# A change to a kernel

A Trainium2 kernel in Tile for eight cores. Each change is traced through the code before it is run; then its result is given, and at the end why.

## The inputs

From the reference program:

~~~python
D_MODEL = 1024
BATCH = 1
SEQ = 256
DEPTH = 2
CHUNK = 64
Q_BLOCK = 128
RMS_EPS = 1e-6
LRU_WIDTH = D_MODEL // 2
LRU_BLOCKS = 8
LRU_BLOCK_DIM = LRU_WIDTH // LRU_BLOCKS
CONV_WIDTH = 4
LRU_C = 8.0
MLSTM_WIDTH = D_MODEL // 2
MLSTM_HEADS = 4
MLSTM_HEAD_DIM = MLSTM_WIDTH // MLSTM_HEADS
AB_IN_COLS = 2 * LRU_WIDTH + 4 * MLSTM_WIDTH + 2 * MLSTM_HEADS
AB_OUT_WIDTH = LRU_WIDTH + MLSTM_WIDTH
DIFF_HEADS = 8
DIFF_V_DIM = D_MODEL // DIFF_HEADS
DIFF_QK_DIM = DIFF_V_DIM // 2
DIFF_WIDTH = DIFF_HEADS * DIFF_V_DIM
N_GROUPS = 4
EXPERTS_PER_GROUP = 8
N_EXPERTS = N_GROUPS * EXPERTS_PER_GROUP
TOP_K = 2
EXPERT_FF = D_MODEL // 2
N_AB_LAYERS = (DEPTH + 1) // 2
N_DIFF_LAYERS = DEPTH // 2
kernel_name = 'chunk_causal_hybrid_rglru_mlstm_diffattn_hmoe'
~~~

The reference program's inputs, by name, type and shape, before any split over the cores:

~~~text
x: bfloat16 [1, 256, 1024]
norm_mix_g: bfloat16 [2, 1024]
norm_ffn_g: bfloat16 [2, 1024]
ab_w_in: bfloat16 [1, 1024, 3080]
ab_w_out: bfloat16 [1, 1024, 1024]
lru_conv_w: bfloat16 [1, 4, 512]
lru_conv_b: bfloat16 [1, 512]
lru_w_r: bfloat16 [1, 8, 64, 64]
lru_b_r: bfloat16 [1, 512]
lru_w_i: bfloat16 [1, 8, 64, 64]
lru_b_i: bfloat16 [1, 512]
lru_lambda: bfloat16 [1, 512]
mlstm_b_i: bfloat16 [1, 4]
mlstm_b_f: bfloat16 [1, 4]
mlstm_norm_g: bfloat16 [1, 4, 128]
diff_w_qkv: bfloat16 [1, 1024, 3072]
diff_w_o: bfloat16 [1, 1024, 1024]
diff_lambda_q1: bfloat16 [1, 64]
diff_lambda_k1: bfloat16 [1, 64]
diff_lambda_q2: bfloat16 [1, 64]
diff_lambda_k2: bfloat16 [1, 64]
diff_norm_g: bfloat16 [1, 8, 128]
moe_w_group: bfloat16 [2, 1024, 4]
moe_b_group: bfloat16 [2, 4]
moe_w_expert: bfloat16 [2, 1024, 32]
moe_b_expert: bfloat16 [2, 32]
moe_w_up: bfloat16 [2, 32, 1024, 1024]
moe_w_down: bfloat16 [2, 32, 512, 1024]
final_norm_g: bfloat16 [1024]
~~~

## The kernel

This version passes the check below. Parts that the changes do not touch are left out, as marked.

~~~python
import math
import numpy as np
import ml_dtypes
import concourse.bass as bass
from concourse import mybir
BF = mybir.dt.bfloat16
F32 = mybir.dt.float32
AF = mybir.ActivationFunctionType
ALU = mybir.AluOpType
AX = mybir.AxisListType
G8 = [list(range(8))]
EPS = 1e-6
BIG = 1e30
CAP = 48
DEPTH = 5
X3 = ("core_a", "core_b", "hbm")
X2 = ("core_a", "core_b")
def input_shard_spec():
    return {
        "ab_w_out": (None, None, X3),
        "lru_conv_w": (None, None, X3),
        "lru_conv_b": (None, X3),
        "lru_w_r": (None, X3, None, None),
        "lru_b_r": (None, X3),
        "lru_w_i": (None, X3, None, None),
        "lru_b_i": (None, X3),
        "lru_lambda": (None, X3),
        "mlstm_b_i": (None, X2),
        "mlstm_b_f": (None, X2),
        "mlstm_norm_g": (None, X2, "hbm"),
        "diff_w_o": (None, None, X3),
        "diff_norm_g": (None, X3, None),
        "moe_w_up": (None, X3, None, None),
        "moe_w_down": (None, X3, None, None),
        "final_norm_g": (X3,),
    }
SHARE = {
# ... lines 38 to 45 left out
}
def _consts():
    p = np.arange(128)[:, None]
    f = np.arange(128)[None, :]
    ident = (p == f).astype(np.float32)
# ... lines 51 to 58 left out
    bias = []
# ... lines 60 to 64 left out
def kernel(tc, ins, outs):
    nc = tc.nc
    out = outs[0]
    from contextlib import ExitStack
    with ExitStack() as es:
        sp = es.enter_context(tc.sbuf_pool(name="sb", bufs=1))
        wp = es.enter_context(tc.sbuf_pool(name="wts", bufs=5))
        pp = es.enter_context(tc.psum_pool(name="ps", bufs=4))
        ET = mybir.EngineType
        with tc.manual_schedule(engines={ET.PE, ET.Activation, ET.DVE}):
            _body(tc, nc, ins, out, sp, wp, pp)
def _body(tc, nc, ins, out, sp, wp, pp):
    def T(shape, dt, name, tag=None):
        tag = tag or name
        return sp.tile(shape, dt, name=name, tag=SHARE.get(tag, tag))
    def ps(dt=F32, tag="psb"):
        n = 512 if dt == F32 else 1024
        return pp.tile([128, n], dt, name=tag, tag=tag)
    def py(dt=F32):
        return ps(dt, "psy")
    mm = nc.tensor.matmul
    act = nc.scalar.activation
    V = nc.vector
    ts, tt_, stt = V.tensor_scalar, V.tensor_tensor, V.scalar_tensor_tensor
    cbn, abn = _consts()
    cbd = nc.inline_tensor(cbn, name="constb")
    abd = nc.inline_tensor(abn, name="attbias")
    pid = nc.sync.partition_id()
# ... lines 93 to 95 left out
    LNEXP, EXPT, SILU = "natural_log_exp_and_others", "exp_and_others", "silu_and_others"
    sq_ = nc.sync.dma_start
    gq = nc.gpsimd.dma_start
    aq = nc.scalar.dma_start
    cb = T([128, 576], BF, name="cb")
    ident, tri, ones, mneg, iota = (
        cb[:, 0:128], cb[:, 128:256], cb[:, 256:384], cb[:, 384:512], cb[:, 512:512 + CAP])
# ... lines 103 to 115 left out
    w_vo = w_all[:, 3072:4672].rearrange("p (k c) -> p k c", k=8)
    sq_(out=w_ag[:, :, 0, :], in_=w_in6[:, :, 0, bass.ds(pid * 64, 64)])
    sq_(out=w_vo[:, :, 192:200], in_=w_in[:, :, 3072:3080])
    sq_(out=w_vo[:, :, 0:64], in_=w_in6[:, :, 4, bass.ds(pid * 64, 64)])
    sq_(out=w_vo[:, :, 128:192], in_=w_in6[:, :, 4, bass.ds(hd * 128 + 64 - (pid % 2) * 64, 64)])
    sq_(out=w_vo[:, :, 64:128], in_=w_in6[:, :, 5, bass.ds(pid * 64, 64)])
    sq_(out=w_ag[:, :, 1, :], in_=w_in6[:, :, 1, bass.ds(pid * 64, 64)])
    for s in range(2):
        sq_(out=w_qk[:, :, s, :], in_=w_in6[:, :, 2 + s, bass.ds(hd * 128, 128)])
    rows = T([10, 128], BF, name="rows")
    for r, n, k in ((4, "lru_conv_w", 4), (0, "lru_conv_b", 1), (1, "lru_lambda", 1), (2, "lru_b_r", 1),
                    (3, "lru_b_i", 1)):
        src = ins[n][0] if k == 4 else ins[n][0:1, :]
        gq(out=rows[r:r + k, :].rearrange("r (u c) -> r u c", u=2),
           in_=src.unsqueeze(1).to_broadcast([k, 2, 64]))
    gq(out=rows[8:9, :], in_=ins["diff_norm_g"][0])
    gq(out=rows[9:10, :], in_=ins["final_norm_g"].rearrange("(o c) -> o c", o=1))
    mb = T([128, 2], BF, name="mb")
    gq(out=mb[:, 0:1], in_=ins["mlstm_b_i"][0].partition_broadcast(128))
    gq(out=mb[:, 1:2], in_=ins["mlstm_b_f"][0].partition_broadcast(128))
    w_ri = T([128, 2, 64], BF, name="w_ri")
    for u in range(2):
        gq(out=w_ri[64 * u:64 * u + 64, 0, :], in_=ins["lru_w_r"][0, 0])
        gq(out=w_ri[64 * u:64 * u + 64, 1, :], in_=ins["lru_w_i"][0, 0])
    mg_row = T([128, 64], BF, name="mg_row")
    gq(out=mg_row[:], in_=ins["mlstm_norm_g"][0, 0].partition_broadcast(128))
    rb = T([128, 2, 36], BF, name="rb")
    gq(out=rb[:, :, 0:4], in_=ins["moe_b_group"].rearrange("l c -> (l c)").partition_broadcast(128).rearrange(
        "p (l c) -> p l c", l=2))
    gq(out=rb[:, :, 4:36], in_=ins["moe_b_expert"].rearrange("l c -> (l c)").partition_broadcast(128).rearrange(
        "p (l c) -> p l c", l=2))
    lq = T([128, 4, 64], BF, name="lq")
    for i, n in enumerate(["diff_lambda_q1", "diff_lambda_k1", "diff_lambda_q2", "diff_lambda_k2"]):
        gq(out=lq[:, i, :], in_=ins[n][0].partition_broadcast(128))
    xo = T([128, 2, 128], BF, name="xo")
    sq_(out=xo[:], in_=ins["x"][0].rearrange("(a p) d -> p a d", p=128)[:, :, bass.ds(pid * 128, 128)])
    wr = T([128, 2, 36], BF, name="wr")
    sq_(out=wr[:, :, 0:4], in_=ins["moe_w_group"][:, bass.ds(pid * 128, 128), :].rearrange("l p c -> p l c"))
    sq_(out=wr[:, :, 4:36], in_=ins["moe_w_expert"][:, bass.ds(pid * 128, 128), :].rearrange("l p c -> p l c"))
    w_out = T([128, 8, 128], BF, name="w_out")
    wo_v = ins["ab_w_out"][0].rearrange("(s r p) d -> s p r d", s=2, p=64)
    for s in range(2):
        sq_(out=w_out[64 * s:64 * s + 64, :, :], in_=wo_v[s])
    abias = T([128, 384], BF, name="abias")
    w_o = T([128, 8, 128], BF, name="w_o")
    wup, wdn = {}, {}
    paced = []
    def pload(dst, src):
        i = nc.sync.dma_start(out=dst, in_=src)
        if len(paced) >= DEPTH:
            tc.add_manual_dep(i.ins, paced[-DEPTH].ins.name, mybir.DependencyInfo(
                mybir.DependencyClass.Sync, mybir.DependencyReason.DATA), reason="pace")
        paced.append(i)
    def load_pair(l, q):
        es = (2 * q, 2 * q + 1)
        for e in es:
            wup[l, e] = wp.tile([128, 8, 1024], BF, name="wup", tag="wup")
            wdn[l, e] = wp.tile([128, 4, 1024], BF, name="wdn", tag="wdn")
            u = ins["moe_w_up"][l, e].rearrange("(k p) f -> p k f", p=128)
            for k in range(8):
                pload(wup[l, e][:, k, :], u[:, k, :])
        for k in range(4):
            for e in es:
                d = ins["moe_w_down"][l, e].rearrange("(k p) f -> p k f", p=128)
                pload(wdn[l, e][:, k, :], d[:, k, :])
    for q in range(2):
        load_pair(0, q)
    w_qkv = T([128, 8, 3, 128], BF, name="w_qkv")
    pload(abias[:], abd[bass.ds(pid, 1)].rearrange("o p k -> (o p) k"))
    wq_v = ins["diff_w_qkv"][0].rearrange("(k p) (s c) -> p k s c", p=128, c=1024)
    for s in range(3):
        for k in range(0, 8, 4):
            pload(w_qkv[:, k:k + 4, s, :], wq_v[:, k:k + 4, s, bass.ds(pid * 128, 128)])
    pload(w_o[:], ins["diff_w_o"][0].rearrange("(r p) d -> p r d", p=128))
    def warm(n):
        p = ps()
        for _ in range(n):
            mm(p[:], lhsT=ident, rhs=cb[:, 0:512], start=True, stop=True)
    one_c = T([128, 1], F32, name="one_c")
    V.memset(one_c[:], 1.0)
# ... lines 196 to 206 left out
    PG = T([128, 2, 4, 64], BF, name="PG")
# ... lines 208 to 214 left out
    stt(junk2[:], xt[:, 1, :], 1.0, xt[:, 1, :], ALU.mult, ALU.mult, accum_out=ssx[:, 1:2])
    def rstd(dst, src, n):
        act(dst, src, AF.Ln, bias=eps_c[:], scale=1.0 / n)
        act(dst, dst, AF.Exp, scale=-0.5)
# ... lines 219 to 228 left out
    identf, trif, onesf = cf[:, 0:128], cf[:, 128:256], cf[:, 256:384]
    xnT = T([128, 8, 256], BF, name="xnT")
    ptr = [py(BF), py(BF)]
    for a in range(2):
        for k in range(8):
            nc.tensor.transpose(ptr[k // 4][:, (k % 4) * 256 + a * 128:(k % 4) * 256 + a * 128 + 128],
                                xn[:, a, k * 128:k * 128 + 128], ident)
    for k in range(8):
        src = ptr[k // 4][:, (k % 4) * 256:(k % 4) * 256 + 256]
        if k % 2 == 0:
            act(xnT[:, k, :], src, AF.Copy, scale=gT[:, k:k + 1])
        else:
            ts(xnT[:, k, :], src, gT[:, k:k + 1], None, ALU.mult)
    pf = T([128, 10], F32, name="pf")
    p = ps(BF)
    nc.tensor.transpose(p[:, 0:10], rows[:], ident[0:10, 0:10])
    V.tensor_copy(pf[:], p[:, 0:10])
    lsl = T([128, 4], F32, name="lsl")
    ts(lsl[:, 0:1], pf[:, 1:2], 0.0, None, ALU.min)
    stt(lsl[:, 1:2], lsl[:, 0:1], 2.0, pf[:, 1:2], ALU.mult, ALU.subtract)
    act(lsl[:, 2:3], lsl[:, 1:2], AF.Exp)
    act(lsl[:, 2:3], lsl[:, 2:3], AF.Ln, bias=one_c[:])
    tt_(lsl[:, 3:4], lsl[:, 0:1], lsl[:, 2:3], ALU.subtract)
    l4 = T([128, 1], F32, name="l4")
    ts(l4[:], lsl[:, 3:4], 4.0, None, ALU.mult)
    hb = T([128, 2], F32, name="hb")
    ts(hb[:], pf[:, 2:4], 0.5, None, ALU.mult)
# ... lines 256 to 308 left out
    gel = T([128, 128], F32, name="gel")
    def ri_act(g):
        for u, pr_ in ((0, p_ri), (64, p_ri2)):
            act(t_ri[u:u + 64, g * 128:g * 128 + 128], pr_[u:u + 64, g * 128:g * 128 + 128], AF.Tanh,
                bias=hb[u:u + 64, g:g + 1], scale=0.5)
# ... lines 314 to 317 left out
    p_qk = py()
# ... lines 319 to 396 left out
    yT = T([128, 256], BF, name="yT0")
# ... lines 398 to 404 left out
    for a in range(2):
        stt(yb[:, a, :], p_n[:, a * 256:a * 256 + 64], dn[:, a:a + 1], og[:, a, :], ALU.mult, ALU.mult)
    hown = T([128, 256], F32, name="h0own")
    p = ps(BF)
    for a in range(2):
        nc.tensor.transpose(p[:, a * 128:a * 128 + 128], xo[:, a, :], ident)
    act(hown[:], p[:, 0:256], AF.Copy)
    p_y = ps(BF)
    for a in range(2):
        nc.tensor.transpose(p_y[0:64, a * 128:a * 128 + 128], yb[:, a, :], ident)
    act(yT[64:128, :], p_y[0:64, 0:256], AF.Copy)
    g_own = T([128, 3], F32, name="g_own")
    wrf = T([128, 2, 36], F32, name="wrf")
    dgn = T([128, 3, 128], F32, name="dgn")
    for l in range(2):
        V.tensor_copy(g_own[:, l:l + 1], gT[:, bass.ds(pidv + (16 + 8 * l), 1)])
    V.tensor_copy(g_own[:, 2:3], gT[:, bass.ds(pidv + 8, 1)])
    for l in range(2):
        ts(wrf[:, l, :], wr[:, l, :], g_own[:, l:l + 1], None, ALU.mult)
        ts(dgn[:, l, :], identf, g_own[:, l:l + 1], None, ALU.mult)
    ts(dgn[:, 2, :], identf, pf[:, 9:10], None, ALU.mult)
    def gather(dst, src, pat, nm):
        with tc.collective(replica_groups=G8, shared_outs=[dst], sems=1, stream=nm) as cc:
            (r,) = cc.sems
            inc = cc.remote_dma_broadcast_einops(dst, src, remote_sem=r, repeat=pat)
            cc.wait_inc(r, inc, acquire=[dst])
    def alltoall(dst, src, nm):
        with tc.collective(replica_groups=G8, shared_outs=[dst], sems=1, stream=nm) as cc:
            (r,) = cc.sems
            inc = cc.remote_dma_broadcast_einops(dst, src, remote_sem=r, rearrange="R p S f -> S p R f")
            cc.wait_inc(r, inc, acquire=[dst])
    def out_proj(l, yT, w, hprev):
        yall = T([128, 8, 256], BF, name=f"yall{l}", tag="yall")
        gather(yall[:], yT[:], "R p f -> S p R f", f"y{l}")
        warm(8)
        p = ps()
        for r in range(8):
            mm(p[:, 0:256], lhsT=w[:, r, :], rhs=yall[:, r, :], start=r == 0, stop=r == 7)
        h = T([128, 256], F32, name=f"hmix{l}")
        for a in range(2):
            c = slice(a * 128, a * 128 + 128)
            tt_(h[:, c], p[:, c], hprev[:, c], ALU.add)
        return h
    def moe(l, h):
        snd = T([128, 202], F32, name=f"snd{l}", tag="snd")
        hq = T([128, 256], F32, name=f"hq{l}", tag="hq")
        p = ps()
        p2 = ps()
        for a in range(2):
            act(hq[:, a * 128:a * 128 + 128], h[:, a * 128:a * 128 + 128], AF.Square)
        for a in range(2):
            mm(p2[:, a * 37:a * 37 + 36], lhsT=h[:, a * 128:a * 128 + 128], rhs=wrf[:, l, :],
               start=True, stop=True)
            mm(p[:, a * 128:a * 128 + 128], lhsT=h[:, a * 128:a * 128 + 128], rhs=dgn[:, l, :],
               start=True, stop=True)
        for a in range(2):
            mm(p2[:, a * 37 + 36:a * 37 + 37], lhsT=hq[:, a * 128:a * 128 + 128], rhs=onesf[:, 0:1],
               start=True, stop=True)
        act(snd[:, 0:128].bitcast(BF), p[:, 0:256], AF.Copy)
        V.tensor_copy(snd[:, 128:202], p2[:, 0:74])
        rc = T([128, 8, 202], F32, name=f"rc{l}", tag="rc")
        gather(rc[:], snd[:], "R p f -> S p R f", f"h{l}")
        rcb = rc[:, :, 0:128].bitcast(BF)
        L = T([128, 2, 37], F32, name=f"L{l}")
        V.tensor_reduce(L[:].rearrange("p a f -> p (a f)"),
                        rc[:, :, 128:202].rearrange("p r f -> p f r"), AX.X, ALU.add)
        rs = T([128, 2], F32, name=f"rs{l}")
        rstd(rs[:], L[:, :, 36], 1024)
        lg = T([128, 2, 36], F32, name=f"lg{l}")
        for a in range(2):
            stt(lg[:, a, :], L[:, a, 0:36], rs[:, a:a + 1], rb[:, l, :], ALU.mult, ALU.add)
        gm = T([128, 2], F32, name=f"gm{l}")
        V.tensor_reduce(gm[:], lg[:, :, 0:4], AX.X, ALU.max)
# ... lines 478 to 492 left out
        tt_(mko[:], emo, mx[:, :, 1:2].to_broadcast([128, 2, 4]), ALU.is_ge)
        p = ps()
        mm(p[:, 0:8], lhsT=tri, rhs=mko[:].rearrange("p a e -> p (a e)"), start=True, stop=False)
        mm(p[:, 4:8], lhsT=ones, rhs=mko[:, 0, :], start=False, stop=True)
        ed = T([128, 2, 5], F32, name=f"ed{l}")
        tt_(ed[:, :, 0:4], emo, mx[:, :, 0:1].to_broadcast([128, 2, 4]), ALU.subtract)
        tt_(ed[:, :, 4:5], mx[:, :, 1:2], mx[:, :, 0:1], ALU.subtract)
        rsm = T([128, 2, 4], F32, name=f"rsm{l}")
        tt_(rsm[:], mko[:], rs[:].unsqueeze(2).to_broadcast([128, 2, 4]), ALU.mult)
        act(ed[:], ed[:], AF.Exp)
        act_set(SILU)
        eq = T([128, 2, 4, CAP], BF, name=f"eq{l}", tag="eq")
        P = T([128, 2, 4, CAP], BF, name=f"P{l}", tag="P")
        for a in range(2):
            tt_(eq[:, a], iota.unsqueeze(1).to_broadcast([128, 4, CAP]),
                p[:, a * 4:a * 4 + 4].unsqueeze(2).to_broadcast([128, 4, CAP]), ALU.is_equal)
        for a in range(2):
            tt_(P[:, a], eq[:, a], rsm[:, a].unsqueeze(2).to_broadcast([128, 4, CAP]), ALU.mult)
        xg = T([128, 8, 4 * CAP], BF, name=f"xg{l}", tag="xg")
        W4 = 4 * CAP
# ... lines 513 to 528 left out
        gto = T([128, 2, 4], F32, name=f"gto{l}")
        tt_(gto[:], ed[:, :, 0:4], mko[:], ALU.mult)
        tt_(gto[:], gto[:], es_[:].unsqueeze(2).to_broadcast([128, 2, 4]), ALU.mult)
        for a in range(2):
            tt_(PG[:, a, :, 0:CAP], eq[:, a], gto[:, a].unsqueeze(2).to_broadcast([128, 4, CAP]), ALU.mult)
        S = T([128, 2, 256], BF, name=f"S{l}", tag="S")
        o = T([128, 2, 1024], BF, name=f"o{l}", tag="o")
        yps = [py() for _ in range(4)]
        for q in range(2):
            for e in (2 * q, 2 * q + 1):
                p = ps()
                for k in range(8):
                    for f in range(8):
                        mm(p[:, f * CAP:f * CAP + CAP], lhsT=wup[l, e][:, k, f * 128:f * 128 + 128],
                           rhs=xg[:, k, e * CAP:e * CAP + CAP], start=k + f == 0, stop=k + f == 14)
                n = 4 * CAP
                sl = T([128, n], F32, name=f"sl{l}{e}", tag=f"sl{e}")
                act(sl[:], p[:, 0:n], AF.Silu)
                tt_(hts[e][:, :, 0:CAP], sl[:].rearrange("p (a c) -> p a c", a=4),
                    p[:, n:2 * n].rearrange("p (a c) -> p a c", a=4), ALU.mult)
                if e == 0:
                    pS = ps(BF)
                    for q2 in range(2):
                        for a in range(2):
                            nc.tensor.transpose(pS[:, q2 * 256 + a * 128:q2 * 256 + a * 128 + 128],
                                                PG[:, a, 2 * q2:2 * q2 + 2, :].rearrange("p e c -> p (e c)"), ident)
                    V.tensor_copy(S[:].rearrange("p q t -> p (q t)"), pS[:, 0:512])
            pd = [ps(), ps()]
            for k in range(4):
                for half in range(2):
                    for j in range(2):
                        mm(pd[half][64 * j:64 * j + 64, :], lhsT=hts[2 * q + j][:, k, :],
                           rhs=wdn[l, 2 * q + j][:, k, half * 512:half * 512 + 512], start=k == 0, stop=k == 3)
            act(o[:, q, 0:512], pd[0][:], AF.Copy)
            V.tensor_copy(o[:, q, 512:1024], pd[1][:])
            for d in range(8):
                mm(yps[d // 2][:, (d % 2) * 256:(d % 2) * 256 + 256], lhsT=o[:, q, d * 128:d * 128 + 128],
                   rhs=S[:, q, :], start=q + d % 2 == 0, stop=q + d % 2 == 2)
        ysn = T([128, 8, 256], BF, name=f"ysn{l}", tag="ysn")
        for d2 in range(4):
            dst = ysn[:, 2 * d2:2 * d2 + 2, :].rearrange("p a t -> p (a t)")
            if d2 % 2 == 0:
                act(dst, yps[d2][:], AF.Copy)
            else:
                V.tensor_copy(dst, yps[d2][:])
        act_set(LNEXP)
        yrc = T([128, 8, 256], BF, name=f"yrc{l}", tag="yrc")
        alltoall(yrc[:], ysn[:], f"m{l}")
        warm(8)
        p = ps()
        for r in range(8):
            mm(p[:, 0:256], lhsT=ident, rhs=yrc[:, r, :], start=r == 0, stop=r == 7)
        hn = T([128, 256], F32, name=f"hmoe{l}")
        tt_(hn[:], p[:, 0:256], h[:], ALU.add)
        return hn
    h1 = out_proj(0, yT, w_out, hown)
    li = 0.8 - 0.6 * math.exp(-0.3)
    lam = T([128, 4], F32, name="lam")
    ljunk = T([128, 64], F32, name="ljunk")
    def lam_ops():
        for i in range(2):
            stt(ljunk[:], lq[:, 2 * i, :], 1.0, lq[:, 2 * i + 1, :], ALU.mult, ALU.mult,
                accum_out=lam[:, i:i + 1])
        act(lam[:, 0:2], lam[:, 0:2], AF.Exp)
        tt_(lam[:, 2:3], lam[:, 1:2], lam[:, 0:1], ALU.subtract)
        ts(lam[:, 3:4], lam[:, 2:3], -li, None, ALU.add)
    nlam = lam[:, 3:4]
    gdn = T([128, 1], F32, name="gdn")
    h2 = moe(0, h1)
    for q in range(2):
        load_pair(1, q)
    def ss_cols(h, dst, l):
        hq = T([128, 256], F32, name=f"hqs{l}")
        act(hq[:], h[:], AF.Square)
        p = ps()
        for a in range(2):
            mm(p[:, a:a + 1], lhsT=hq[:, a * 128:a * 128 + 128], rhs=onesf[:, 0:1], start=True, stop=True)
        V.tensor_copy(dst, p[:, 0:2])
    s3 = T([128, 130], F32, name="s3")
    ts(s3[:, 0:128].bitcast(BF), h2[:], g_own[:, 2:3], None, ALU.mult)
    ss_cols(h2, s3[:, 128:130], 0)
    r3 = T([128, 8, 130], F32, name="r3")
    gather(r3[:], s3[:], "R p f -> S p R f", "a1")
    lam_ops()
    ts(gdn[:], pf[:, 8:9], 1.0 - li, None, ALU.mult)
    warm(8)
    r3b = r3[:, :, 0:128].bitcast(BF)
    p_qk = ps()
    for s in range(2):
        for r in range(8):
            mm(p_qk[:, s * 256:s * 256 + 256], lhsT=w_qkv[:, r, s, :], rhs=r3b[:, r, 0:256],
               start=r == 0, stop=r == 7)
    ss3 = T([128, 2], F32, name="ss3")
    V.tensor_reduce(ss3[:], r3[:, :, 128:130].rearrange("p r f -> p f r"), AX.X, ALU.add)
    rs3 = T([128, 2], F32, name="rs3")
    rstd(rs3[:], ss3[:], 1024)
    dg = T([128, 256], F32, name="dg")
    for a in range(2):
        ts(dg[:, a * 128:a * 128 + 128], identf, rs3[:, a:a + 1], None, ALU.mult)
    p_b = ps()
    mm(p_b[:, 0:256], lhsT=onesf, rhs=dg[:], start=True, stop=True)
    p_v = ps()
    for a in range(2):
        for r in range(8):
            mm(p_v[:, a * 128:a * 128 + 128], lhsT=r3b[:, r, a * 128:a * 128 + 128], rhs=w_qkv[:, r, 2, :],
               start=r == 0, stop=r == 7)
    rbc = T([128, 256], F32, name="rbc")
    V.tensor_copy(rbc[:], p_b[:, 0:256])
    q1 = T([128, 256], BF, name="q1")
    k1 = T([128, 256], BF, name="k1")
    vv = T([128, 2, 128], BF, name="vv")
    stt(q1[:], p_qk[:, 0:256], 0.125, rbc[:], ALU.mult, ALU.mult)
    tt_(k1[:], p_qk[:, 256:512], rbc[:], ALU.mult)
    for a in range(2):
        act(vv[:, a, :], p_v[:, a * 128:a * 128 + 128], AF.Copy, scale=rs3[:, a:a + 1])
    nm = T([128, 4], F32, name="nm")
    sm = T([128, 4], F32, name="sm")
    pr = [T([128, 384], BF, name=f"pr{c}") for c in range(2)]
    prT = [T([128, 384], BF, name=f"prT{c}") for c in range(2)]
    segs = [(0, 128), (128, 256)]
    psc = []
    for c in range(2):
        p = py()
        psc.append(p)
        for a in range(2):
            off, n = segs[a]
            mm(p[:, off:off + n], lhsT=q1[64 * c:64 * c + 64, a * 128:a * 128 + 128],
               rhs=k1[64 * c:64 * c + 64, 0:n], start=True, stop=False)
            mm(p[:, off:off + n], lhsT=ident, rhs=abias[:, off:off + n], start=False, stop=True)
    for c in range(2):
        p = psc[c]
        for a in range(2):
            off, n = segs[a]
            i = 2 * a + c
            V.tensor_reduce(nm[:, i:i + 1], p[:, off:off + n], AX.X, ALU.max, negate=True)
            act(pr[c][:, off:off + n], p[:, off:off + n], AF.Exp, bias=nm[:, i:i + 1],
                accum_out=sm[:, i:i + 1])
    p_o = py()
    for c in range(2):
        p = ps(BF)
        for i in range(3):
            nc.tensor.transpose(p[:, i * 128:i * 128 + 128], pr[c][:, i * 128:i * 128 + 128], ident)
        if c == 0:
            V.tensor_copy(prT[c][:], p[:, 0:384])
        else:
            act(prT[c][:, 0:128], p[:, 0:128], AF.Copy)
            V.tensor_copy(prT[c][:, 128:384], p[:, 128:384])
    for c in range(2):
        mm(p_o[:, c * 256:c * 256 + 128], lhsT=prT[c][:, 0:128], rhs=vv[:, 0, :], start=True, stop=True)
        mm(p_o[:, c * 256 + 128:c * 256 + 256], lhsT=prT[c][:, 128:256], rhs=vv[:, 0, :], start=True, stop=False)
        mm(p_o[:, c * 256 + 128:c * 256 + 256], lhsT=prT[c][:, 256:384], rhs=vv[:, 1, :], start=False, stop=True)
    V.reciprocal(sm[:], sm[:])
    ts(sm[:].rearrange("p (a c) -> p a c", a=2)[:, :, 1], sm[:].rearrange("p (a c) -> p a c", a=2)[:, :, 1],
       nlam, None, ALU.mult)
    tmp = T([128, 256], F32, name="dtmp")
    oo = T([128, 256], F32, name="oo")
    osq = T([128, 128], F32, name="osq")
    on = T([128, 256], BF, name="on")
    sso = T([128, 2], F32, name="sso")
    for a in range(2):
        c = slice(a * 128, a * 128 + 128)
        act(tmp[:, c], p_o[:, 256 + a * 128:384 + a * 128], AF.Copy, scale=sm[:, 2 * a + 1:2 * a + 2])
        stt(oo[:, c], p_o[:, c], sm[:, 2 * a:2 * a + 1], tmp[:, c], ALU.mult, ALU.add)
    for a in range(2):
        c = slice(a * 128, a * 128 + 128)
        act(osq[:], oo[:, c], AF.Square, accum_out=sso[:, a:a + 1])
    rstd(sso[:], sso[:], 128)
    for a in range(2):
        c = slice(a * 128, a * 128 + 128)
        ts(on[:, c], oo[:, c], sso[:, a:a + 1], None, ALU.mult)
    p = ps(BF)
    for a in range(2):
        nc.tensor.transpose(p[:, a * 128:a * 128 + 128], on[:, a * 128:a * 128 + 128], ident)
    yT1 = T([128, 256], BF, name="yT1")
    act(yT1[:, 0:128], p[:, 0:128], AF.Copy, scale=gdn[:])
    ts(yT1[:, 128:256], p[:, 128:256], gdn[:], None, ALU.mult)
    h3 = out_proj(1, yT1, w_o, h2)
    h4 = moe(1, h3)
    s6 = T([128, 130], F32, name="s6")
    p = ps()
    for a in range(2):
        mm(p[:, a * 128:a * 128 + 128], lhsT=h4[:, a * 128:a * 128 + 128], rhs=dgn[:, 2, :], start=True, stop=True)
    ss_cols(h4, s6[:, 128:130], 1)
    V.tensor_copy(s6[:, 0:128].bitcast(BF), p[:, 0:256])
    r6 = T([128, 8, 130], F32, name="r6")
    gather(r6[:], s6[:], "R p f -> S p R f", "f")
    r6b = r6[:, :, 0:128].bitcast(BF)
    ss6 = T([128, 2], F32, name="ss6")
    V.tensor_reduce(ss6[:], r6[:, :, 128:130].rearrange("p r f -> p f r"), AX.X, ALU.add)
    rstd(ss6[:], ss6[:], 1024)
    ot = T([128, 2, 8, 128], BF, name="ot")
    act(ot[:, 0], r6b[:, :, 0:128], AF.Copy, scale=ss6[:, 0:1])
    ts(ot[:, 1], r6b[:, :, 128:256], ss6[:, 1:2], None, ALU.mult)
    nc.scalar.dma_start(out=out[0, 0:128, :], in_=ot[:, 0].rearrange("p r d -> p (r d)"))
    nc.sync.dma_start(out=out[0, 128:256, :], in_=ot[:, 1].rearrange("p r d -> p (r d)"))
~~~

## The check

Each version is built for the chip and then run in the instruction-level simulator with its race detector on. The run must end, and the outputs must be finite and agree with the reference within bounds. A version can fail by a data race, a semaphore race, a deadlock, NaN or inf, wrong values, a read of memory that it has not written, or a refusal by the build. The simulator fills memory that was never written with NaN and refuses most reads of bytes that still belong to an earlier tile. Tile gives a tile its slot at its first write; tiles of one tag take their slots in the order in which the code first writes them, while other ready work may be reordered; a deadlock over slots is found when the kernel is built. The race detector takes semaphore waits and drains, with what follows from them, as order. Queue order serves between TensorE's matmuls and transposes, except in the row-tile case below; on another engine it does not order a compute instruction's write after an earlier compute instruction's read, whatever the distance. It also counts as data races, when nothing orders them, two engines on one PSUM bank and 32-partition quadrant, reads included; two matmuls from different row tiles of one tiling mode into one bank and quadrant; and two Pool instructions in which different Q7 cores both read or both write the same 16 partitions, the cores being counted from each operand's start partition. A wait on an engine's compute instruction covers its earlier compute instructions. Most reads of SBUF or PSUM bytes last written under another tensor's name are refused, padding included.

## Change 1, to the kernel above

~~~diff
--- before.py
+++ after.py
@@ -13,6 +13,7 @@
 BIG = 1e30
 CAP = 48
 DEPTH = 5
+N0, N1, N2, N3, N4, N5 = 17, 5, 31, 5, 14, 5
 X3 = ("core_a", "core_b", "hbm")
 X2 = ("core_a", "core_b")
 def input_shard_spec():
@@ -122,14 +123,13 @@
     sq_(out=w_ag[:, :, 1, :], in_=w_in6[:, :, 1, bass.ds(pid * 64, 64)])
     for s in range(2):
         sq_(out=w_qk[:, :, s, :], in_=w_in6[:, :, 2 + s, bass.ds(hd * 128, 128)])
-    rows = T([10, 128], BF, name="rows")
+    rows = T([9, 128], BF, name="rows")
     for r, n, k in ((4, "lru_conv_w", 4), (0, "lru_conv_b", 1), (1, "lru_lambda", 1), (2, "lru_b_r", 1),
                     (3, "lru_b_i", 1)):
         src = ins[n][0] if k == 4 else ins[n][0:1, :]
         gq(out=rows[r:r + k, :].rearrange("r (u c) -> r u c", u=2),
            in_=src.unsqueeze(1).to_broadcast([k, 2, 64]))
     gq(out=rows[8:9, :], in_=ins["diff_norm_g"][0])
-    gq(out=rows[9:10, :], in_=ins["final_norm_g"].rearrange("(o c) -> o c", o=1))
     mb = T([128, 2], BF, name="mb")
     gq(out=mb[:, 0:1], in_=ins["mlstm_b_i"][0].partition_broadcast(128))
     gq(out=mb[:, 1:2], in_=ins["mlstm_b_f"][0].partition_broadcast(128))
@@ -147,6 +147,8 @@
     lq = T([128, 4, 64], BF, name="lq")
     for i, n in enumerate(["diff_lambda_q1", "diff_lambda_k1", "diff_lambda_q2", "diff_lambda_k2"]):
         gq(out=lq[:, i, :], in_=ins[n][0].partition_broadcast(128))
+    fg = T([128, 128], BF, name="fg")
+    gq(out=fg[:], in_=ins["final_norm_g"][0:128].partition_broadcast(128))
     xo = T([128, 2, 128], BF, name="xo")
     sq_(out=xo[:], in_=ins["x"][0].rearrange("(a p) d -> p a d", p=128)[:, :, bass.ds(pid * 128, 128)])
     wr = T([128, 2, 36], BF, name="wr")
@@ -160,12 +162,15 @@
     w_o = T([128, 8, 128], BF, name="w_o")
     wup, wdn = {}, {}
     paced = []
+    def after(i, j):
+        tc.add_manual_dep(i.ins, j.ins.name, mybir.DependencyInfo(
+            mybir.DependencyClass.Sync, mybir.DependencyReason.DATA), reason="pace")
     def pload(dst, src):
         i = nc.sync.dma_start(out=dst, in_=src)
         if len(paced) >= DEPTH:
-            tc.add_manual_dep(i.ins, paced[-DEPTH].ins.name, mybir.DependencyInfo(
-                mybir.DependencyClass.Sync, mybir.DependencyReason.DATA), reason="pace")
+            after(i, paced[-DEPTH])
         paced.append(i)
+        return i
     def load_pair(l, q):
         es = (2 * q, 2 * q + 1)
         for e in es:
@@ -173,20 +178,30 @@
             wdn[l, e] = wp.tile([128, 4, 1024], BF, name="wdn", tag="wdn")
             u = ins["moe_w_up"][l, e].rearrange("(k p) f -> p k f", p=128)
             for k in range(8):
-                pload(wup[l, e][:, k, :], u[:, k, :])
+                yield pload(wup[l, e][:, k, :], u[:, k, :])
         for k in range(4):
             for e in es:
                 d = ins["moe_w_down"][l, e].rearrange("(k p) f -> p k f", p=128)
-                pload(wdn[l, e][:, k, :], d[:, k, :])
-    for q in range(2):
-        load_pair(0, q)
-    w_qkv = T([128, 8, 3, 128], BF, name="w_qkv")
-    pload(abias[:], abd[bass.ds(pid, 1)].rearrange("o p k -> (o p) k"))
-    wq_v = ins["diff_w_qkv"][0].rearrange("(k p) (s c) -> p k s c", p=128, c=1024)
-    for s in range(3):
-        for k in range(0, 8, 4):
-            pload(w_qkv[:, k:k + 4, s, :], wq_v[:, k:k + 4, s, bass.ds(pid * 128, 128)])
-    pload(w_o[:], ins["diff_w_o"][0].rearrange("(r p) d -> p r d", p=128))
+                yield pload(wdn[l, e][:, k, :], d[:, k, :])
+    w_qkv = []
+    def load_all():
+        yield from load_pair(0, 0)
+        yield from load_pair(0, 1)
+        w_qkv.append(T([128, 8, 3, 128], BF, name="w_qkv"))
+        yield pload(abias[:], abd[bass.ds(pid, 1)].rearrange("o p k -> (o p) k"))
+        wq_v = ins["diff_w_qkv"][0].rearrange("(k p) (s c) -> p k s c", p=128, c=1024)
+        for s in range(3):
+            for k in range(0, 8, 4):
+                yield pload(w_qkv[0][:, k:k + 4, s, :], wq_v[:, k:k + 4, s, bass.ds(pid * 128, 128)])
+        yield pload(w_o[:], ins["diff_w_o"][0].rearrange("(r p) d -> p r d", p=128))
+        yield from load_pair(1, 0)
+        yield from load_pair(1, 1)
+    loads = load_all()
+    def stream(n, gate=None):
+        for m, i in zip(range(n), loads):
+            if m == 0 and gate is not None:
+                after(i, gate)
+    stream(N0)
     def warm(n):
         p = ps()
         for _ in range(n):
@@ -239,10 +254,10 @@
             act(xnT[:, k, :], src, AF.Copy, scale=gT[:, k:k + 1])
         else:
             ts(xnT[:, k, :], src, gT[:, k:k + 1], None, ALU.mult)
-    pf = T([128, 10], F32, name="pf")
+    pf = T([128, 9], F32, name="pf")
     p = ps(BF)
-    nc.tensor.transpose(p[:, 0:10], rows[:], ident[0:10, 0:10])
-    V.tensor_copy(pf[:], p[:, 0:10])
+    nc.tensor.transpose(p[:, 0:9], rows[:], ident[0:9, 0:9])
+    V.tensor_copy(pf[:], p[:, 0:9])
     lsl = T([128, 4], F32, name="lsl")
     ts(lsl[:, 0:1], pf[:, 1:2], 0.0, None, ALU.min)
     stt(lsl[:, 1:2], lsl[:, 0:1], 2.0, pf[:, 1:2], ALU.mult, ALU.subtract)
@@ -412,17 +427,14 @@
     p_y = ps(BF)
     for a in range(2):
         nc.tensor.transpose(p_y[0:64, a * 128:a * 128 + 128], yb[:, a, :], ident)
-    act(yT[64:128, :], p_y[0:64, 0:256], AF.Copy)
+    stream(N1, act(yT[64:128, :], p_y[0:64, 0:256], AF.Copy))
     g_own = T([128, 3], F32, name="g_own")
     wrf = T([128, 2, 36], F32, name="wrf")
-    dgn = T([128, 3, 128], F32, name="dgn")
     for l in range(2):
         V.tensor_copy(g_own[:, l:l + 1], gT[:, bass.ds(pidv + (16 + 8 * l), 1)])
     V.tensor_copy(g_own[:, 2:3], gT[:, bass.ds(pidv + 8, 1)])
     for l in range(2):
         ts(wrf[:, l, :], wr[:, l, :], g_own[:, l:l + 1], None, ALU.mult)
-        ts(dgn[:, l, :], identf, g_own[:, l:l + 1], None, ALU.mult)
-    ts(dgn[:, 2, :], identf, pf[:, 9:10], None, ALU.mult)
     def gather(dst, src, pat, nm):
         with tc.collective(replica_groups=G8, shared_outs=[dst], sems=1, stream=nm) as cc:
             (r,) = cc.sems
@@ -448,22 +460,25 @@
     def moe(l, h):
         snd = T([128, 202], F32, name=f"snd{l}", tag="snd")
         hq = T([128, 256], F32, name=f"hq{l}", tag="hq")
-        p = ps()
+        hgb = T([128, 256], BF, name=f"hgb{l}", tag="hgb")
+        p = ps(BF)
         p2 = ps()
-        for a in range(2):
-            act(hq[:, a * 128:a * 128 + 128], h[:, a * 128:a * 128 + 128], AF.Square)
+        act(hq[:], h[:], AF.Square)
+        ts(hgb[:], h[:], g_own[:, l:l + 1], None, ALU.mult)
         for a in range(2):
             mm(p2[:, a * 37:a * 37 + 36], lhsT=h[:, a * 128:a * 128 + 128], rhs=wrf[:, l, :],
                start=True, stop=True)
-            mm(p[:, a * 128:a * 128 + 128], lhsT=h[:, a * 128:a * 128 + 128], rhs=dgn[:, l, :],
-               start=True, stop=True)
+        for a in range(2):
+            nc.tensor.transpose(p[:, a * 128:a * 128 + 128], hgb[:, a * 128:a * 128 + 128], ident)
         for a in range(2):
             mm(p2[:, a * 37 + 36:a * 37 + 37], lhsT=hq[:, a * 128:a * 128 + 128], rhs=onesf[:, 0:1],
                start=True, stop=True)
         act(snd[:, 0:128].bitcast(BF), p[:, 0:256], AF.Copy)
-        V.tensor_copy(snd[:, 128:202], p2[:, 0:74])
+        last = V.tensor_copy(snd[:, 128:202], p2[:, 0:74])
+        stream((N2, 99)[l], last)
         rc = T([128, 8, 202], F32, name=f"rc{l}", tag="rc")
         gather(rc[:], snd[:], "R p f -> S p R f", f"h{l}")
+        warm(16)
         rcb = rc[:, :, 0:128].bitcast(BF)
         L = T([128, 2, 37], F32, name=f"L{l}")
         V.tensor_reduce(L[:].rearrange("p a f -> p (a f)"),
@@ -499,6 +514,7 @@
         tt_(ed[:, :, 4:5], mx[:, :, 1:2], mx[:, :, 0:1], ALU.subtract)
         rsm = T([128, 2, 4], F32, name=f"rsm{l}")
         tt_(rsm[:], mko[:], rs[:].unsqueeze(2).to_broadcast([128, 2, 4]), ALU.mult)
+        warm(2)
         act(ed[:], ed[:], AF.Exp)
         act_set(SILU)
         eq = T([128, 2, 4, CAP], BF, name=f"eq{l}", tag="eq")
@@ -534,6 +550,10 @@
         S = T([128, 2, 256], BF, name=f"S{l}", tag="S")
         o = T([128, 2, 1024], BF, name=f"o{l}", tag="o")
         yps = [py() for _ in range(4)]
+        def scatter(q):
+            for d in range(8):
+                mm(yps[d // 2][:, (d % 2) * 256:(d % 2) * 256 + 256], lhsT=o[:, q, d * 128:d * 128 + 128],
+                   rhs=S[:, q, :], start=q + d % 2 == 0, stop=q + d % 2 == 2)
         for q in range(2):
             for e in (2 * q, 2 * q + 1):
                 p = ps()
@@ -546,13 +566,15 @@
                 act(sl[:], p[:, 0:n], AF.Silu)
                 tt_(hts[e][:, :, 0:CAP], sl[:].rearrange("p (a c) -> p a c", a=4),
                     p[:, n:2 * n].rearrange("p (a c) -> p a c", a=4), ALU.mult)
-                if e == 0:
+                if e == 1:
                     pS = ps(BF)
                     for q2 in range(2):
                         for a in range(2):
                             nc.tensor.transpose(pS[:, q2 * 256 + a * 128:q2 * 256 + a * 128 + 128],
                                                 PG[:, a, 2 * q2:2 * q2 + 2, :].rearrange("p e c -> p (e c)"), ident)
                     V.tensor_copy(S[:].rearrange("p q t -> p (q t)"), pS[:, 0:512])
+            if q == 1:
+                scatter(0)
             pd = [ps(), ps()]
             for k in range(4):
                 for half in range(2):
@@ -561,26 +583,35 @@
                            rhs=wdn[l, 2 * q + j][:, k, half * 512:half * 512 + 512], start=k == 0, stop=k == 3)
             act(o[:, q, 0:512], pd[0][:], AF.Copy)
             V.tensor_copy(o[:, q, 512:1024], pd[1][:])
-            for d in range(8):
-                mm(yps[d // 2][:, (d % 2) * 256:(d % 2) * 256 + 256], lhsT=o[:, q, d * 128:d * 128 + 128],
-                   rhs=S[:, q, :], start=q + d % 2 == 0, stop=q + d % 2 == 2)
+        scatter(1)
         ysn = T([128, 8, 256], BF, name=f"ysn{l}", tag="ysn")
         for d2 in range(4):
             dst = ysn[:, 2 * d2:2 * d2 + 2, :].rearrange("p a t -> p (a t)")
             if d2 % 2 == 0:
                 act(dst, yps[d2][:], AF.Copy)
             else:
-                V.tensor_copy(dst, yps[d2][:])
+                last = V.tensor_copy(dst, yps[d2][:])
+        if l == 0:
+            stream(N3, last)
         act_set(LNEXP)
         yrc = T([128, 8, 256], BF, name=f"yrc{l}", tag="yrc")
         alltoall(yrc[:], ysn[:], f"m{l}")
-        warm(8)
         p = ps()
-        for r in range(8):
-            mm(p[:, 0:256], lhsT=ident, rhs=yrc[:, r, :], start=r == 0, stop=r == 7)
-        hn = T([128, 256], F32, name=f"hmoe{l}")
-        tt_(hn[:], p[:, 0:256], h[:], ALU.add)
-        return hn
+        if l == 0:
+            mm(p[:, 0:256], lhsT=identf, rhs=h[:], start=True, stop=False)
+            warm(6)
+            for r in range(8):
+                mm(p[:, 0:256], lhsT=ident, rhs=yrc[:, r, :], start=False, stop=r == 7)
+        else:
+            for a in range(2):
+                mm(p[:, a * 128:a * 128 + 128], lhsT=h[:, a * 128:a * 128 + 128], rhs=identf,
+                   start=a == 0, stop=False)
+            warm(6)
+            for a in range(2):
+                for r in range(8):
+                    mm(p[:, a * 128:a * 128 + 128], lhsT=yrc[:, r, a * 128:a * 128 + 128], rhs=ident,
+                       start=False, stop=a * r == 7)
+        return p
     h1 = out_proj(0, yT, w_out, hown)
     li = 0.8 - 0.6 * math.exp(-0.3)
     lam = T([128, 4], F32, name="lam")
@@ -594,30 +625,33 @@
         ts(lam[:, 3:4], lam[:, 2:3], -li, None, ALU.add)
     nlam = lam[:, 3:4]
     gdn = T([128, 1], F32, name="gdn")
-    h2 = moe(0, h1)
-    for q in range(2):
-        load_pair(1, q)
-    def ss_cols(h, dst, l):
-        hq = T([128, 256], F32, name=f"hqs{l}")
-        act(hq[:], h[:], AF.Square)
-        p = ps()
-        for a in range(2):
-            mm(p[:, a:a + 1], lhsT=hq[:, a * 128:a * 128 + 128], rhs=onesf[:, 0:1], start=True, stop=True)
-        V.tensor_copy(dst, p[:, 0:2])
+    p_h2 = moe(0, h1)
     s3 = T([128, 130], F32, name="s3")
-    ts(s3[:, 0:128].bitcast(BF), h2[:], g_own[:, 2:3], None, ALU.mult)
-    ss_cols(h2, s3[:, 128:130], 0)
+    hq = T([128, 256], F32, name="hqs0")
+    act(hq[:], p_h2[:, 0:256], AF.Square)
+    ts(s3[:, 0:128].bitcast(BF), p_h2[:, 0:256], g_own[:, 2:3], None, ALU.mult)
+    p = ps()
+    for a in range(2):
+        mm(p[:, a:a + 1], lhsT=hq[:, a * 128:a * 128 + 128], rhs=onesf[:, 0:1], start=True, stop=True)
+    stream(N4, V.tensor_copy(s3[:, 128:130], p[:, 0:2]))
     r3 = T([128, 8, 130], F32, name="r3")
     gather(r3[:], s3[:], "R p f -> S p R f", "a1")
+    h2 = T([128, 256], F32, name="hmoe0")
+    act(h2[:], p_h2[:, 0:256], AF.Copy)
     lam_ops()
     ts(gdn[:], pf[:, 8:9], 1.0 - li, None, ALU.mult)
     warm(8)
     r3b = r3[:, :, 0:128].bitcast(BF)
-    p_qk = ps()
-    for s in range(2):
+    wq = w_qkv[0]
+    p_q, p_k, p_b, p_v = py(), py(), ps(), ps()
+    def qkv_mm(p, s):
         for r in range(8):
-            mm(p_qk[:, s * 256:s * 256 + 256], lhsT=w_qkv[:, r, s, :], rhs=r3b[:, r, 0:256],
+            mm(p[:, 0:256], lhsT=wq[:, r, s, :], rhs=r3b[:, r, 0:256], start=r == 0, stop=r == 7)
+    def v_mm(a):
+        for r in range(8):
+            mm(p_v[:, a * 128:a * 128 + 128], lhsT=r3b[:, r, a * 128:a * 128 + 128], rhs=wq[:, r, 2, :],
                start=r == 0, stop=r == 7)
+    qkv_mm(p_q, 0)
     ss3 = T([128, 2], F32, name="ss3")
     V.tensor_reduce(ss3[:], r3[:, :, 128:130].rearrange("p r f -> p f r"), AX.X, ALU.add)
     rs3 = T([128, 2], F32, name="rs3")
@@ -625,91 +659,95 @@
     dg = T([128, 256], F32, name="dg")
     for a in range(2):
         ts(dg[:, a * 128:a * 128 + 128], identf, rs3[:, a:a + 1], None, ALU.mult)
-    p_b = ps()
     mm(p_b[:, 0:256], lhsT=onesf, rhs=dg[:], start=True, stop=True)
-    p_v = ps()
-    for a in range(2):
-        for r in range(8):
-            mm(p_v[:, a * 128:a * 128 + 128], lhsT=r3b[:, r, a * 128:a * 128 + 128], rhs=w_qkv[:, r, 2, :],
-               start=r == 0, stop=r == 7)
+    qkv_mm(p_k, 1)
+    v_mm(0)
     rbc = T([128, 256], F32, name="rbc")
     V.tensor_copy(rbc[:], p_b[:, 0:256])
     q1 = T([128, 256], BF, name="q1")
     k1 = T([128, 256], BF, name="k1")
     vv = T([128, 2, 128], BF, name="vv")
-    stt(q1[:], p_qk[:, 0:256], 0.125, rbc[:], ALU.mult, ALU.mult)
-    tt_(k1[:], p_qk[:, 256:512], rbc[:], ALU.mult)
-    for a in range(2):
+    stt(q1[:], p_q[:, 0:256], 0.125, rbc[:], ALU.mult, ALU.mult)
+    tt_(k1[:], p_k[:, 0:256], rbc[:], ALU.mult)
+    def vv_evac(a):
         act(vv[:, a, :], p_v[:, a * 128:a * 128 + 128], AF.Copy, scale=rs3[:, a:a + 1])
     nm = T([128, 4], F32, name="nm")
     sm = T([128, 4], F32, name="sm")
     pr = [T([128, 384], BF, name=f"pr{c}") for c in range(2)]
     prT = [T([128, 384], BF, name=f"prT{c}") for c in range(2)]
     segs = [(0, 128), (128, 256)]
-    psc = []
-    for c in range(2):
-        p = py()
-        psc.append(p)
-        for a in range(2):
-            off, n = segs[a]
-            mm(p[:, off:off + n], lhsT=q1[64 * c:64 * c + 64, a * 128:a * 128 + 128],
-               rhs=k1[64 * c:64 * c + 64, 0:n], start=True, stop=False)
-            mm(p[:, off:off + n], lhsT=ident, rhs=abias[:, off:off + n], start=False, stop=True)
-    for c in range(2):
-        p = psc[c]
-        for a in range(2):
-            off, n = segs[a]
+    psc = [py(), py()]
+    def scores(a):
+        off, n = segs[a]
+        for c in range(2):
+            mm(psc[a][:, c * n:c * n + n], lhsT=q1[64 * c:64 * c + 64, a * 128:a * 128 + 128],
+               rhs=k1[64 * c:64 * c + 64, 0:n], start=c == 0, stop=False)
+            mm(psc[a][:, c * n:c * n + n], lhsT=ident, rhs=abias[:, off:off + n], start=False, stop=c == 1)
+    def exps(a):
+        off, n = segs[a]
+        for c in range(2):
             i = 2 * a + c
-            V.tensor_reduce(nm[:, i:i + 1], p[:, off:off + n], AX.X, ALU.max, negate=True)
-            act(pr[c][:, off:off + n], p[:, off:off + n], AF.Exp, bias=nm[:, i:i + 1],
+            V.tensor_reduce(nm[:, i:i + 1], psc[a][:, c * n:c * n + n], AX.X, ALU.max, negate=True)
+            act(pr[c][:, off:off + n], psc[a][:, c * n:c * n + n], AF.Exp, bias=nm[:, i:i + 1],
                 accum_out=sm[:, i:i + 1])
-    p_o = py()
-    for c in range(2):
-        p = ps(BF)
-        for i in range(3):
-            nc.tensor.transpose(p[:, i * 128:i * 128 + 128], pr[c][:, i * 128:i * 128 + 128], ident)
-        if c == 0:
-            V.tensor_copy(prT[c][:], p[:, 0:384])
-        else:
-            act(prT[c][:, 0:128], p[:, 0:128], AF.Copy)
-            V.tensor_copy(prT[c][:, 128:384], p[:, 128:384])
-    for c in range(2):
-        mm(p_o[:, c * 256:c * 256 + 128], lhsT=prT[c][:, 0:128], rhs=vv[:, 0, :], start=True, stop=True)
-        mm(p_o[:, c * 256 + 128:c * 256 + 256], lhsT=prT[c][:, 128:256], rhs=vv[:, 0, :], start=True, stop=False)
-        mm(p_o[:, c * 256 + 128:c * 256 + 256], lhsT=prT[c][:, 256:384], rhs=vv[:, 1, :], start=False, stop=True)
-    V.reciprocal(sm[:], sm[:])
-    ts(sm[:].rearrange("p (a c) -> p a c", a=2)[:, :, 1], sm[:].rearrange("p (a c) -> p a c", a=2)[:, :, 1],
-       nlam, None, ALU.mult)
+    def prob_t(a, c, p):
+        for i in (0,) if a == 0 else (1, 2):
+            nc.tensor.transpose(p[:, c * 384 + i * 128:c * 384 + i * 128 + 128],
+                                pr[c][:, i * 128:i * 128 + 128], ident)
     tmp = T([128, 256], F32, name="dtmp")
     oo = T([128, 256], F32, name="oo")
     osq = T([128, 128], F32, name="osq")
     on = T([128, 256], BF, name="on")
     sso = T([128, 2], F32, name="sso")
-    for a in range(2):
+    def mix(a, p_o):
         c = slice(a * 128, a * 128 + 128)
-        act(tmp[:, c], p_o[:, 256 + a * 128:384 + a * 128], AF.Copy, scale=sm[:, 2 * a + 1:2 * a + 2])
-        stt(oo[:, c], p_o[:, c], sm[:, 2 * a:2 * a + 1], tmp[:, c], ALU.mult, ALU.add)
-    for a in range(2):
-        c = slice(a * 128, a * 128 + 128)
-        act(osq[:], oo[:, c], AF.Square, accum_out=sso[:, a:a + 1])
-    rstd(sso[:], sso[:], 128)
-    for a in range(2):
-        c = slice(a * 128, a * 128 + 128)
+        V.reciprocal(sm[:, 2 * a:2 * a + 2], sm[:, 2 * a:2 * a + 2])
+        ts(sm[:, 2 * a + 1:2 * a + 2], sm[:, 2 * a + 1:2 * a + 2], nlam, None, ALU.mult)
+        act(tmp[:, c], p_o[:, 128:256], AF.Copy, scale=sm[:, 2 * a + 1:2 * a + 2])
+        stt(oo[:, c], p_o[:, 0:128], sm[:, 2 * a:2 * a + 1], tmp[:, c], ALU.mult, ALU.add)
+        stt(osq[:], oo[:, c], 1.0, oo[:, c], ALU.mult, ALU.mult, accum_out=sso[:, a:a + 1])
+        rstd(sso[:, a:a + 1], sso[:, a:a + 1], 128)
         ts(on[:, c], oo[:, c], sso[:, a:a + 1], None, ALU.mult)
+    scores(0)
+    scores(1)
+    v_mm(1)
+    exps(0)
+    vv_evac(0)
+    pt0 = ps(BF)
+    for c in range(2):
+        prob_t(0, c, pt0)
+    exps(1)
+    for c in range(2):
+        V.tensor_copy(prT[c][:, 0:128], pt0[:, c * 384:c * 384 + 128])
+    po0 = py()
+    for c in range(2):
+        mm(po0[:, c * 128:c * 128 + 128], lhsT=prT[c][:, 0:128], rhs=vv[:, 0, :], start=True, stop=True)
+    pt1 = ps(BF)
+    for c in range(2):
+        prob_t(1, c, pt1)
+    vv_evac(1)
+    V.tensor_copy(prT[0][:, 128:384], pt1[:, 128:384])
+    act(prT[1][:, 128:384], pt1[:, 512:768], AF.Copy)
+    mix(0, po0)
+    po1 = py()
+    for c in range(2):
+        mm(po1[:, c * 128:c * 128 + 128], lhsT=prT[c][:, 128:256], rhs=vv[:, 0, :], start=True, stop=False)
+        mm(po1[:, c * 128:c * 128 + 128], lhsT=prT[c][:, 256:384], rhs=vv[:, 1, :], start=False, stop=True)
+    mix(1, po1)
     p = ps(BF)
     for a in range(2):
         nc.tensor.transpose(p[:, a * 128:a * 128 + 128], on[:, a * 128:a * 128 + 128], ident)
     yT1 = T([128, 256], BF, name="yT1")
     act(yT1[:, 0:128], p[:, 0:128], AF.Copy, scale=gdn[:])
-    ts(yT1[:, 128:256], p[:, 128:256], gdn[:], None, ALU.mult)
+    stream(N5, ts(yT1[:, 128:256], p[:, 128:256], gdn[:], None, ALU.mult))
     h3 = out_proj(1, yT1, w_o, h2)
-    h4 = moe(1, h3)
+    p_h4 = moe(1, h3)
     s6 = T([128, 130], F32, name="s6")
-    p = ps()
-    for a in range(2):
-        mm(p[:, a * 128:a * 128 + 128], lhsT=h4[:, a * 128:a * 128 + 128], rhs=dgn[:, 2, :], start=True, stop=True)
-    ss_cols(h4, s6[:, 128:130], 1)
-    V.tensor_copy(s6[:, 0:128].bitcast(BF), p[:, 0:256])
+    hq = T([128, 256], F32, name="hqs1")
+    for a in range(2):
+        c = slice(a * 128, a * 128 + 128)
+        act(hq[:, c], p_h4[:, c], AF.Square, accum_out=s6[:, 128 + a:129 + a])
+        tt_(s6[:, a * 64:a * 64 + 64].bitcast(BF), p_h4[:, c], fg[:], ALU.mult)
     r6 = T([128, 8, 130], F32, name="r6")
     gather(r6[:], s6[:], "R p f -> S p R f", "f")
     r6b = r6[:, :, 0:128].bitcast(BF)
@@ -717,7 +755,7 @@
     V.tensor_reduce(ss6[:], r6[:, :, 128:130].rearrange("p r f -> p f r"), AX.X, ALU.add)
     rstd(ss6[:], ss6[:], 1024)
     ot = T([128, 2, 8, 128], BF, name="ot")
-    act(ot[:, 0], r6b[:, :, 0:128], AF.Copy, scale=ss6[:, 0:1])
+    ts(ot[:, 0], r6b[:, :, 0:128], ss6[:, 0:1], None, ALU.mult)
     ts(ot[:, 1], r6b[:, :, 128:256], ss6[:, 1:2], None, ALU.mult)
     nc.scalar.dma_start(out=out[0, 0:128, :], in_=ot[:, 0].rearrange("p r d -> p (r d)"))
     nc.sync.dma_start(out=out[0, 128:256, :], in_=ot[:, 1].rearrange("p r d -> p (r d)"))
~~~

### Trace

1. Hunks in order.
 - Constants N0..N5.
 - `rows`/`pf` go from 10 to 9 entries, and `fg` [128,128] BF is loaded on the Pool queue.
 - `after`, `pload` returning its instruction, `load_pair` and `load_all` as generators, `stream`. These touch tags wup and wdn (5 slots each) and the tiles w_qkv, abias and w_o.
 - Transpose of 9 rows.
 - `stream(N1, ...)`; `dgn` removed.
 - moe: `hgb`, bf16 transposes into `p`, `warm(16)`, `warm(2)`, S transposes at e == 1, `scatter(q)` deferred, `stream(N3)`, residual added in PSUM, PSUM tile returned.
 - Layer 1: p_q, p_k, psc, po0, po1 on tag psy; p_b, p_v, pt0, pt1 on tag psb; score banks indexed by a.
 - Final part reads `p_h4` with tokens on partitions; `ot[:, 0]` moves to DVE.

2. Load counts. One pair yields 2·8 + 4·2 = 24. The whole stream is 24+24+1+6+1+24+24 = 104. `zip(range(n), loads)` pulls range first, so an exhausted range drops no load. Cumulative: 17, 22, 53, 67, 72, 77, and 99 takes the remaining 27.
 moe(0) needs 48, and 53 are emitted before its gather. w_qkv is items 50–55 and w_o is 56; N3 reaches 67 before `wq = w_qkv[0]` is read. moe(1) needs all 104, emitted before its expert matmuls. Every weight byte has a writer ahead of its reader.

3. Could a load wait on something behind it? wup order: layer 0 experts 0–3 take four slots and [1,0] the fifth. [1,1] (items 65–72) needs [0,0] released. It is first written under N3, after all layer-0 expert matmuls in the code. wdn[1,1] is written under N5 and [1,2], [1,3] under the last stream, also after their predecessors' readers.
 Gates are ACT or DVE instructions already emitted, and pacing points five loads back. Every edge points backward, so no cycle appears. The SHARE lines are left out, so whether w_qkv's later first write meets another tile of its tag cannot be seen.

4. The 9-column transpose. Input [9,128], identity [9,9], output `p[:, 0:9]` in bf16. The Trainium skill's PSUM page says a 2-byte transpose writes pairs, and an odd last slot is paired with zero. Element 8 sits at byte 16, the low half of an aligned word, so it lands correctly and only column 9 is zeroed. `V.tensor_copy(pf[:], p[:, 0:9])` never reads column 9. A builder check on odd counts cannot be seen; values are right. Rows 0–8 are all written: 0,1,2,3,4–7,8.

5. `fg`: `final_norm_g` is sharded X3, so the core holds 128 entries and `[0:128]` is in bounds. The load precedes `tt_(..., fg[:], ...)` and is Tile-tracked. `pf[:, 9:10]` had one reader, the removed dgn line. `dgn`'s other readers in print are gone too.

6. moe send. Old: h.T times diag(g), rounded on evacuation. New: `hgb` = h·g in bf16, then transpose: [token, feature], columns a·128. Same layout, same single rounding. The output dtype BF matches the input. `p2` columns: 0–35, 36, 37–72, 73 = 74 written, 74 copied.

7. Warm tiles: each takes a psb slot with no reader. With p and p2 before, and the rank tile `p` held across `warm(2)`, at most a few of four slots are live. In the expert loop the order is p(e0), p(e1), pS, pd0, pd1; pd1 needs p(e0), released by Silu and the multiply already issued. No stall cycle.

8. Scatter. Does deferral break accumulation? For q=0, d even starts and clears the bank, then d odd has start False, finds clear bits and overwrites. For q=1 all start False and add. Nothing else touches those banks between. `o[:, 0]` and S are written (S at e == 1, q = 0) before `scatter(0)` at q = 1. Values hold.

9. Residual. l=0: identf.T @ h starts the bank's columns 0:256, and the eight bf16 matmuls add. l=1: a=0 starts; a=1, start False, columns 128:256, finds clear bits and overwrites. Then `yrc[:, r, a cols]` against ident adds [token, feature]. `stop=a * r == 7` is true only at a=1, r=7, and stop has no effect on values. The `warm(6)` tile is a separate bank.

10. p_h2 is read by ACT Square, DVE `ts` and a later ACT Copy. Both engines on one bank: Tile serializes same-bank pairs within a tensor. h2 is written before out_proj reads it. The slot is held over one `ps()` only, so psb has room.

11. Layer-1 banks. psy first writes: p_q, p_k, psc0, psc1, po0, po1. po0 needs p_q released by the q1 `stt`, and po1 needs p_k released by `tt_(k1...)`; both precede. psb: p_b, p_v, pt0, pt1, with p_v held until `vv_evac(1)`; four suffice. `v_mm(1)` with start clears bits but keeps columns 0:128, whose group is complete.

12. Row tiles. `scores(a)` now puts c=0 (operands at partitions 0–63) and c=1 (64–127) into one bank psc[a], all quadrants; before, each c had its own bank. Are these two row tiles unordered in one bank? Between them stands `mm(psc[a][...], lhsT=ident, rhs=abias...)`, a 128-row matmul. It is not a row tile of the same mode, so queue order serves from c=0 to it and from it to c=1, and the chain orders the pair. The TensorE page also states that matmuls start and end in program order. If the detector compares the pair without that chain, it reports a race; this stays the sharpest doubt.

13. Score flags: start only at c=0; c=1 writes columns n:2n with clear bits, overwrites, then its bias adds. For a=1, 2·256 = 512 columns, one bank exactly.

14. Probabilities. pt0 holds columns 0:128 and 384:512; pt1 holds 128:384 and 512:768, within 1024. The copies read exactly those. po columns c·128; `mix` uses 0:128 with sm[2a] and 128:256 with sm[2a+1]·nlam: old formula. sm columns for a=0, scaled on DVE, and columns 2 and 3, written by ACT, are separate bytes. The per-column rstd needs Ln and Exp, both in the LNEXP set.

15. Final. s6 columns a·64..+64 viewed as bf16 give 128 each; 128+a holds the sum over features, matching the old ones-matmul. All 130 columns are written. One PSUM operand per `tt_`.

16. Weighing: no certain fault. The riskiest new access is the pair of row tiles in psc[a], closed by the full-array `lhsT=ident` matmul between them. Next come the odd transpose and the unseen SHARE map. The forecast is a pass, with a data race as the main alternative.

Verdict before the run: it passes the check (chance of passing: 66 in 100).

### Result

The version failed with a data race.

~~~text
concourse.bass_interp.WorkerRaceCondition: Worker process crashed during simulation: 1 (exit code 1), 2 (exit code 1), 3 (exit code 1), 4 (exit code 1), 5 (exit code 1), 6 (exit code 1), 7 (exit code 1), 8 (exit code 1)
Worker 1 raised bass_rust.PsumBankConflict: PSUM bank conflict (core 0): PE WRITE(psy_1147) and the earlier PE WRITE(psy_1147) both use PSUM bank 4, partitions 0-31, and nothing orders them: the earlier instruction is PE instruction #1040 and engine PE is only synchronized with PE instructions through #1022. PSUM collision: two Tensor Engine matmuls from different row tiles (stationary operands at SBUF partitions 0 and 64, tiling mode 64x128) write the same PSUM bank quadrant (partitions 0-127 and 0-127) without ordering. The PE array runs different row tiles of one tiling mode concurrently; o [cut]
Prior Instruction I-1154 :  PE Matmult wait:S[DVE_88]>=124 out=[dt.float32@psy_1147_set:[[512, 128], [1, 128]]] in=[dt.bfloat16@k1_1137_set:[[256, 64], [1, 128]], dt.bfloat16@q1_1136_set:[[256, 64], [1, 128]]] start_tensor_calc=True stop_tensor_calc=False tile_size=(64, 128) tile_position=(0, 0) ldweights=False  layer=timed_kernel
Current Instruction I-1156 :  PE Matmult out=[dt.float32@psy_1147_set+128:[[512, 128], [1, 128]]] in=[dt.bfloat16@k1_1137_set+16384:[[256, 64], [1, 128]], dt.bfloat16@q1_1136_set+16384:[[256, 64], [1, 128]]] start_tensor_calc=False stop_tensor_calc=False tile_size=(64, 128) tile_position=(64, 0) ldweights=False  layer=timed_kernel
Prior Instruction Traceback:
File "kernel.py", line 76, in kernel
_body(tc, nc, ins, out, sp, wp, pp)
File "kernel.py", line 711, in _body
scores(0)
File "kernel.py", line 683, in scores
mm(psc[a][:, c * n:c * n + n], lhsT=q1[64 * c:64 * c + 64, a * 128:a * 128 + 128],
~~~

## Trying a fix

Step 12 named this pair but wrongly let the `lhsT=ident` matmul between them close it. In `scores(0)`, I-1154 (c=0, operands from partition 0) writes columns 0:128 of psy_1147 and I-1156 (c=1, from partition 64) writes from column 128, both in bank 4. They are different row tiles of mode 64x128. The earlier write is PE instruction #1040, while PE is synchronized only through #1022; the bias matmul between adds no wait. The line indexing the bank by `psc[a]` set this off, and `scores(1)` repeats it. The message is cut. The repair can give each row tile its own bank: `psc[c]` with columns `off:off + n` does so within two tiles, for both writes and `exps` reads. Because `start` clears a bank, each c then needs its own start.

~~~diff
--- before.py
+++ after.py
@@ -681,13 +681,13 @@
         off, n = segs[a]
         for c in range(2):
-            mm(psc[a][:, c * n:c * n + n], lhsT=q1[64 * c:64 * c + 64, a * 128:a * 128 + 128],
-               rhs=k1[64 * c:64 * c + 64, 0:n], start=c == 0, stop=False)
-            mm(psc[a][:, c * n:c * n + n], lhsT=ident, rhs=abias[:, off:off + n], start=False, stop=c == 1)
+            mm(psc[c][:, off:off + n], lhsT=q1[64 * c:64 * c + 64, a * 128:a * 128 + 128],
+               rhs=k1[64 * c:64 * c + 64, 0:n], start=True, stop=False)
+            mm(psc[c][:, off:off + n], lhsT=ident, rhs=abias[:, off:off + n], start=False, stop=True)
     def exps(a):
         off, n = segs[a]
         for c in range(2):
             i = 2 * a + c
-            V.tensor_reduce(nm[:, i:i + 1], psc[a][:, c * n:c * n + n], AX.X, ALU.max, negate=True)
-            act(pr[c][:, off:off + n], psc[a][:, c * n:c * n + n], AF.Exp, bias=nm[:, i:i + 1],
+            V.tensor_reduce(nm[:, i:i + 1], psc[c][:, off:off + n], AX.X, ALU.max, negate=True)
+            act(pr[c][:, off:off + n], psc[c][:, off:off + n], AF.Exp, bias=nm[:, i:i + 1],
                 accum_out=sm[:, i:i + 1])
     def prob_t(a, c, p):
~~~

Each score bank now receives one row tile plus full-array bias matmuls, as in the passing kernel. Columns 0:128 and 128:384 fit 512. The a=1 start clears bits after the a=0 group is complete and leaves its data. Both score calls precede `exps`, so sharing a bank across a adds no slot cycle, and psy still has four live tiles at most. The unrun attention tail, second moe and final gather could hide another fault; a pass is likelier. Chance of passing: 84 in 100.

The patched version passed the check.

The run confirms that a bank per row tile removes the race, and that no later fault stopped the check; the version was not run on a chip. The patch cures the fault. It gives up the change's bank per a: `exps(0)` now reads the banks that `scores(1)` writes, so it waits for it. No other printed place needs the mend.

## Why change 1 failed

The deciding rule stands in the check: queue order serves between TensorE instructions, except across row tiles, and matmuls from two row tiles of one tiling mode may not write one bank and quadrant with nothing to order them. A matmul of another mode between them adds no wait. Before the change, one `p = py()` per c kept the two row tiles in separate banks.

On a chip, the Trainium skill's PSUM page reports error 1004 or wrong sums, as measured, for such writes overlapping. Whether a full-array matmul between them prevents the overlap was not run, so harm here is unclear.

The trace in hindsight. Step 12 found the pair and then closed it wrongly: "so queue order serves from c=0 to it and from it to c=1, and the chain orders the pair." It assumed that order composes through a matmul of another mode. Program-order start and end, also cited, does not exclude overlap: the TensorE page shows row tiles starting about 4 ns apart. Step 16 rested the pass on that closure. The patched version leaves the bias matmul in its place between the row tiles and gives each row tile its own bank and start.

Three other slips change no verdict. Step 2's running totals skip 58: they are 17, 22, 53, 58, 72, 77, so N3 reaches 58, not 67, still past w_o at 56. Step 3 puts the first write of `wup` [1,1], item 65, under N3; it falls under N4 (59–72), which is later still. Step 10 says that the slot of `p_h2` is held over one `ps()` only; after its first write, the `warm(6)` tile and the `p` for the sums of squares make two, still within the four slots.

To carry over. When a regrouping puts matmuls from different row tiles of one tiling mode (here with operands at partitions 0 and 64) into one PSUM bank and quadrant, treat them as unordered, whatever columns they write, unless a wait or an explicit drain orders them, and do not count a full-array matmul issued between them as a separator.
